# A change to a kernel

A Trainium2 kernel in raw Bass. Each change is traced through the code before it is run; then its result is given, and at the end why.

## The inputs

From the reference program:

~~~python
D_MODEL = 1024
BATCH = 1
SEQ = 256
DEPTH = 2
N_META = 16
D_ATTN = D_MODEL // 2
D_RNN = D_MODEL - D_ATTN
N_HEADS = 8
QK_NOPE = 64
QK_ROPE = 32
QK_HEAD = QK_NOPE + QK_ROPE
V_HEAD = D_ATTN // N_HEADS
Q_LORA = 384
KV_LORA = 256
ROPE_BASE = 10000.0
N_RNN_BLOCKS = 8
RNN_BLOCK = D_RNN // N_RNN_BLOCKS
CONV_W = 4
LRU_C = 8.0
D_FF = 2816
N_EXPERTS = 8
TOP_K = 2
D_FF_EXPERT = 1408
Q_BLOCK = 128
EPS = 1e-6
N_DENSE = (DEPTH + 1) // 2
N_MOE = DEPTH // 2
SPLITS = (Q_LORA, Q_LORA + KV_LORA, Q_LORA + KV_LORA + QK_ROPE, Q_LORA + KV_LORA + QK_ROPE + D_RNN)
D_IN = Q_LORA + KV_LORA + QK_ROPE + 2 * D_RNN
kernel_name = "hymba_mla_rglru_moe_trunk"
~~~

The reference program's inputs, by name, type and shape:

~~~text
x: float32 [1, 256, 1024]
positions: int32 [1, 256]
meta_tokens: float32 [16, 1024]
norm_mix_g: float32 [2, 1024]
w_in: float32 [2, 1024, 1696]
q_norm_g: float32 [2, 384]
w_uq: float32 [2, 384, 768]
kv_norm_g: float32 [2, 256]
w_ukv: float32 [2, 256, 1024]
q_head_g: float32 [2, 96]
k_head_g: float32 [2, 96]
conv_w: float32 [2, 4, 512]
conv_b: float32 [2, 512]
w_a: float32 [2, 8, 64, 64]
b_a: float32 [2, 512]
w_i: float32 [2, 8, 64, 64]
b_i: float32 [2, 512]
lru_lambda: float32 [2, 512]
attn_out_g: float32 [2, 512]
rnn_out_g: float32 [2, 512]
w_out: float32 [2, 1024, 1024]
norm_ffn_g: float32 [2, 1024]
ffn_w_gate: float32 [1, 1024, 2816]
ffn_w_up: float32 [1, 1024, 2816]
ffn_w_down: float32 [1, 2816, 1024]
router_w: float32 [1, 1024, 8]
moe_w_gate: float32 [1, 8, 1024, 1408]
moe_w_up: float32 [1, 8, 1024, 1408]
moe_w_down: float32 [1, 8, 1408, 1024]
~~~

## The kernel

This version passes the check below. Parts that the changes do not touch are left out, as marked.

~~~python
import concourse.bass as bass
from concourse import mybir
from concourse.alu_op_type import AluOpType as ALU
from contextlib import ExitStack, contextmanager
import numpy as np
F32 = mybir.dt.float32
F32R = mybir.dt.float32r
I32 = mybir.dt.int32
U32 = mybir.dt.uint32
ACT = mybir.ActivationFunctionType
AX = mybir.AxisListType
P = 128
D = 1024
KD = D // P
SEQ, NMETA = 256, 16
T = SEQ + NMETA
DEPTH = 2
DH2 = D // 2
CH = DH2 // P
NH, NOPE, ROPE = 8, 64, 32
QKH = NOPE + ROPE
VH = DH2 // NH
QL, KVL = 384, 256
QC, KVC = QL // P, KVL // P
# ... lines 25 to 28 left out
NE, FE = 8, 1408
# ... lines 30 to 32 left out
RAW = 4
# ... lines 34 to 37 left out
HALF_A = 6 * P
HALF_B = FE - HALF_A
# ... lines 40 to 49 left out
C_OWN = C_LATK + 1
# ... lines 51 to 76 left out
ROWS = {}
# ... lines 78 to 84 left out
def columns(inputs):
    c = np.zeros((P, P), np.float32)
    for name, (first, per) in ROWS.items():
        a = inputs["q_head_g" if name == "q_rope_g" else name]
        if name == "q_rope_g":
            c[:, first:first + DEPTH] = np.tile(a[:, NOPE:QKH], (1, P // ROPE)).T
# ... lines 91 to 100 left out
def first_token(l):
    return TILES[tiles(l)[0]][0]
class Block:
    def __init__(self, bank, order, before, per_order=0, per_before=0):
        self.bank, self.order, self.before = bank, order, before
# ... lines 106 to 108 left out
    def emptied(self, i=0):
# ... lines 110 to 112 left out
        self.order, self.before, self.blocks, self.turn = 0, [0] * 8, {}, 0
    def add(self, name, bank=None):
# ... lines 115 to 129 left out
    def link(self, ins):
        ins.then_inc(self.sem, 1)
        self.n += 1
        self.eng.wait_ge(self.sem, self.base + self.n)
# ... lines 134 to 142 left out
PARTS = 4
MIX_SPLIT = 23
# ... lines 145 to 148 left out
W_IN_PIECES = [(0, m * P, P) for m in range(QC)] + [(1, 0, P), (1, P, P), (1, KVL + ROPE - QKH, QKH)]
# ... lines 150 to 163 left out
N_FF = 2 * (FF // GC) + KD
MIX0 = [0, PER_MIX + N_FF]
SPLIT0 = [0, MIX_SPLIT + 2 * N_FF]
# ... lines 167 to 274 left out
def build(nc, ins, out):
# ... lines 276 to 278 left out
    with ExitStack() as ctx:
        def sem(name):
            return ctx.enter_context(nc.semaphore(name))
        def sb(name, shape, dt=F32, to=ctx):
            return to.enter_context(nc.sbuf_tensor(name, shape, dt))
# ... lines 284 to 290 left out
        u32 = sb("u32", [P, KD, T])
# ... lines 292 to 314 left out
        rsb = sb("rsb", [P, T])
# ... lines 316 to 321 left out
        gt = sb("gt", [P, CH, T], to=mixer)
        xc = sb("xc", [P, CH, T], to=mixer)
        ta = sb("ta", [P, CH, T], to=mixer)
# ... lines 325 to 334 left out
        cq = sb("cq", [P, QC, T], to=latent)
# ... lines 336 to 390 left out
        filled = sem("filled")
        emptied = [sem(f"emptied{b}") for b in range(8)]
        x_in = [sem(f"x{n}_in") for n in range(PARTS)]
        first_in = [sem(f"first{n}_in") for n in range(PARTS - 1)]
# ... lines 395 to 411 left out
        squares = sem("squares")
# ... lines 413 to 432 left out
        gsq_done = sem("gsq_done")
        ginner = sem("ginner")
        gtanh = sem("gtanh")
        osq_done = sem("osq_done")
        rnn_done = sem("rnn_done")
# ... lines 438 to 489 left out
        def col(name, l, k=0, rows=slice(0, P)):
            first, per = ROWS[name]
            n = first + l * per + k
            return vec[rows, n:n + 1]
# ... lines 494 to 498 left out
        def bank(b, rows=slice(0, P), cols=slice(0, T)):
            return ps[rows, b.bank, cols]
# ... lines 501 to 552 left out
        def matmul3(pe, dst, w, xs, start, stop, swap=False):
            (wh, wl), (xh, xl) = w, xs
            pe.matmul(dst, wh, xh, start=start, stop=False, skip_group_check=True)
            pe.matmul(dst, wh, xl, start=False, stop=False, skip_group_check=True)
            return pe.matmul(dst, wl, xh, start=False, stop=stop, skip_group_check=True)
# ... lines 558 to 564 left out
        def _(sp):
# ... lines 566 to 570 left out
            def mixer_loads(l):
                pieces = {0: 4, 1: 7, 2: 9, 3: 11, 6: 13, 7: 15, 8: 17, 9: 19, 10: 21, 11: 23}
                for j in range(PER_MIX):
# ... lines 574 to 590 left out
                    if not l and not j:
                        for m in range(PARTS):
                            v = slice(2 * m, 2 * m + 2)
                            if m:
                                sp.dma_start(hT[:, v, :], ins["tokens"][:, v, :]).then_inc(x_in[m], 16)
                            sp.dma_start(slot_of(n, k, c)[:, v, :], src[:, v, :])                              .then_inc(landed[n % RAW] if m == PARTS - 1 else first_in[m], 16)
# ... lines 597 to 601 left out
                    if j == 3:
# ... lines 603 to 606 left out
                        for kind, name in enumerate(("w_a", "w_i")):
                            for s in range(2):
                                r = slice(64 * s, 64 * s + 64)
# ... lines 610 to 634 left out
            def expert_loads(done):
                with sp.Fori(0, NE) as e:
                    for j in range(PER_EXPERT):
                        n = MOE0 + j
                        freed(n, need_lo=MOES0 + 2 * (j - RAW + 1) + EP * (e + done))
                        if j < 8:
                            hf, kind, kk = j // 4, j // 2 % 2, j % 2
                            c0, c = (0, HALF_A) if hf == 0 else (HALF_A, HALF_B)
                            src = eg[kind][bass.ds(e, 1), :, 4 * kk:4 * kk + 4, c0:c0 + c]
# ... lines 644 to 659 left out
        def _(pool):
# ... lines 661 to 673 left out
            r = slice(0, P)
# ... lines 675 to 720 left out
            for l in range(DEPTH):
# ... lines 722 to 727 left out
                own = con[:, C_OWN:C_OWN + NH].rearrange("p (h o) -> p h o", o=1).to_broadcast([P, NH, VH])
                v0 = vt[:, 0, :].rearrange("p (h d) -> p h d", h=NH)
                pool.tensor_tensor(v0, v0, own, ALU.mult).then_inc(v0_done, 1)
# ... lines 731 to 800 left out
        def _(act):
# ... lines 802 to 812 left out
            def split(s, land, src, i=0, chunks=0):
                if land == MIX0[0] and s < PARTS - 1:
# ... lines 815 to 819 left out
                elif s >= SPL:
                    old = [(l, s - SPL - SPLIT0[l]) for l in range(DEPTH) if 0 <= s - SPL - SPLIT0[l] < PARTS - 1]
                    if old:
                        act.wait_ge(part_used, (PARTS - 1) * old[0][0] + old[0][1] + 1)
# ... lines 824 to 826 left out
            def mix(l, *js):
                for j in js:
                    split(SPLIT0[l] + j, *mix_piece(l, j))
            def ff(c, i=0, chunks=0):
                split(FFS0 + c, *ff_piece(c), i, chunks)
            def take(b, dst, func=ACT.Copy, rows=slice(0, P), cols=slice(0, T), done=None, i=0, **kw):
                act.wait_ge(filled, b.ready(i))
                act.activation(dst, bank(b, rows, cols), func, **kw).then_inc(emptied[b.bank], 1)
            def chunk(phase, c, c0, split_it=True):
                act.wait_ge(h_done, KD * phase + c + 1)
                l, g = divmod(phase, 2)
                if split_it:
                    act.activation(uhi[:, c, c0:T], hT[:, c, c0:T], ACT.Copy,
                                   scale=col(("norm_mix_g", "norm_ffn_g")[g], l, c)).then_inc(uhi_done, 1)
                dst = u32 if split_it else qT
                act.activation(dst[:, c, c0:T], hT[:, c, c0:T], ACT.Square).then_inc(nsq_done, 1)
            def root_all(b, dst, n, done):
                act.wait_ge(filled, b.ready())
                act.activation(dst, bank(b), ACT.Sqrt, bias=eps[:, :], scale=1.0 / n).then_inc(emptied[b.bank], 1)
                act.wait_ge(emptied[b.bank], b.before + 1)
                mark().then_inc(done, 1)
            def root_rows(b, rows):
                act.wait_ge(filled, b.ready())
                act.activation(rr[0:rows, :], bank(b, slice(0, rows)), ACT.Sqrt, bias=eps[0:rows, :])\
# ... lines 851 to 853 left out
            def first_high(c):
                act.wait_ge(x_in[c // 2], 16)
                act.activation(uhi[:, c, :], hT[:, c, :], ACT.Copy, scale=col("norm_mix_g", 0, c)).then_inc(uhi_done, 1)
            def first_squares(cs):
                for c in cs:
                    act.activation(u32[:, c, :], hT[:, c, :], ACT.Square).then_inc(nsq_done, 1)
            def tables():
# ... lines 861 to 865 left out
                act.activation(spt[:, 1, :], spt[:, 0, :], ACT.Exp, scale=-1.0).then_inc(splus_e, 1)
# ... lines 867 to 870 left out
            def tokens_high(hf):
                for t in range(2):
                    b = B["ut", t, hf]
                    act.wait_ge(filled, b.ready())
                    v = slice(t * D + hf * 512, t * D + hf * 512 + 512)
                    act.activation(uhi[:, :, :].rearrange("p k t -> p (k t)")[:, v], ps[:, b.bank, :], ACT.Copy)                       .then_inc(tok_hi, 1)
            act.wait_ge(vec_in, 16)
            for m in range(PARTS):
# ... lines 879 to 882 left out
            mix(0, PARTS, PARTS + 1, PARTS + 2)
            for l in range(DEPTH):
                c0 = first_token(l)
                if l:
                    mix(l, 0, 1)
                    chunk(2, KD - 2, 0)
                    chunk(2, KD - 1, 0)
                    mix(l, 2, 3, PARTS, PARTS + 1, PARTS + 2)
                take(B[l, "n1part"], rsb[:, :])
                root_all(B[l, "n1ss"], rsb[:, :], ROPE * D, n1_root)
                for k, (name, c) in enumerate(IN_BLOCKS[:NB - CH]):
                    if (name, c) == ("xr", 2):
                        root_rows(B[l, "latss"], 2 * ROPE)
                    if name == "xr" and c == 0:
                        act.wait_ge(cq_raw, 6 * l + 6)
                        act.activation(u32[:, 0:QC, :], cq[:, :, :], ACT.Square).then_inc(squares, 1)
                        act.activation(u32[:, QC:QC + KVC, :], ckv[:, :, :], ACT.Square).then_inc(squares, 1)
                        act.activation(kr[NOPE:QKH, 2, :], kr[NOPE:QKH, 0, :], ACT.Square).then_inc(krsq_done, 1)
                    mix(l, *later(k))
                    if (name, c) == ("xr", 2):
                        if not l:
                            tables()
                        mark(ACT.Tanh)
                def query_ropes():
                    for j in range(2):
                        b = B[l, "qro", j]
                        act.wait_ge(filled, b.ready())
                        act.activation(ksq[:, 4 + j, :], bank(b), ACT.Copy, scale=col("q_rope_g", l))
                        act.activation(u32[:, 4 + j, :], bank(b), ACT.Square).then_inc(emptied[b.bank], 1)
                def pairs(name, dst, sq, js):
                    for j in js:
                        b = B[l, name, j]
                        act.wait_ge(filled, b.ready())
                        for i in range(2):
                            act.activation(dst[0:NOPE, 2 * j + i, :], bank(b, slice(NOPE * i, NOPE * (i + 1))), ACT.Copy)
                        act.activation(sq[:, j, :], bank(b), ACT.Square).then_inc(emptied[b.bank], 1)
                query_ropes()
                pairs("qn", qT, u32, range(2))
                act.wait_ge(hba_done, 1)
                for name, dst, bias in (("wa", ta, hba), ("wi", tb, hbi)):
                    for c in range(CH):
# ... lines 924 to 926 left out
                        act.activation(dst[:, c, :], bank(b), ACT.Tanh, bias=bias[:, n:n + 1], scale=0.5)\
# ... lines 928 to 931 left out
                def decay_exp():
                    for c in range(CH):
                        n = l * CH + c
                        act.activation(xr[:, c, 0:T], ta[:, c, :], ACT.Exp, bias=nsp4[:, n:n + 1], scale=nsp4[:, n:n + 1])
                    mark().then_inc(decay_done, 1)
                    act.wait_ge(decay_done, l + 1)
                def decay_tanh():
                    for c in range(CH):
                        n = l * CH + c
                        act.activation(ta[:, c, :], ta[:, c, :], ACT.Tanh, bias=sp4[:, n:n + 1], scale=sp4[:, n:n + 1])\
                           .then_inc(th_done, 1)
                def value_block(t):
                    take(B[l, "v", t], vt[:, t, :], cols=slice(0, DH2))
                decay_exp()
                pairs("qn", qT, u32, range(2, NH // 2))
# ... lines 947 to 952 left out
                act.activation(ta[:, :, :], ta[:, :, :], ACT.Sqrt, scale=0.25).then_inc(root_done, 1)
                for t in range(3):
                    value_block(t)
                b = B[l, "qrt"]
                act.wait_ge(filled, b.ready())
                for t in range(3):
                    n = TILES[t][1]
                    heads_at = ps[0:n, b.bank, P * t:P * t + P].rearrange("p (g i) -> p g i", i=ROPE)[:, :, 0:2]
                    q = act.activation(rt[0:n, t, :].rearrange("p (g i) -> p g i", i=2), heads_at, ACT.Copy, scale=QKH ** -0.5)
                q.then_inc(emptied[b.bank], 1)
                mark().then_inc(qscale_done, 1)
                mark(ACT.Exp)
                def gate_square(c):
                    act.wait_ge(gt_done, CH * l + c + 1)
                    act.activation(ta[:, c, :], gt[:, c, :], ACT.Square).then_inc(gsq_done, 1)
                def gate_tanh(c):
                    act.wait_ge(ginner, CH * l + c + 1)
                    act.activation(ta[:, c, :], ta[:, c, :], ACT.Tanh, scale=0.7978845608028654 * 0.044715).then_inc(gtanh, 1)
                def rnn_square(c):
                    act.wait_ge(rnn_done, CH * l + c + 1)
                    act.activation(ta[:, c, :], xc[:, c, :], ACT.Square).then_inc(squares, 1)
                def exponential(t, h):
                    lead, n = TILES[t]
                    keys = lead + n
                    act.activation(scores[t][0:n, h, 0:keys], scores[t][0:n, h, 0:keys], ACT.Exp,
                                   bias=small[0:n, t, 1, h:h + 1], accum_out=small[0:n, t, 2, h:h + 1]).then_inc(exp_done, 1)
                def turned(t, h):
# ... lines 980 to 990 left out
                def rn_high(c):
                    act.wait_ge(rnn_done, CH * l + c + 1)
                    act.activation(rnh[:, c, c0:T], xc[:, c, c0:T], ACT.Copy, scale=col("rnn_out_g", l, c)).then_inc(mixhi, 1)
                def exponentials(t, after=None):
# ... lines 995 to 999 left out
                    for h in range(NH):
                        exponential(t, h)
                        if after is not None:
# ... lines 1003 to 1009 left out
                def out_squares(t):
# ... lines 1011 to 1014 left out
                    act.activation(to, osb_of(t), ACT.Square,
# ... lines 1016 to 1023 left out
                b = B[l, "gt", CH - 1]
# ... lines 1025 to 1062 left out
                for t in tl:
                    if t == 2:
                        take(B[l, "rnbc"], rr[:, c0:T], cols=slice(c0, T))
                    out_high(t)
                for m in range(KD):
# ... lines 1068 to 1075 left out
                    chunk(2 * l + 1, m, c0, split_it=l == 0)
                if l == 0:
# ... lines 1078 to 1080 left out
                    act.activation(rsb[:, :], ps[:, 4, 0:T], ACT.Copy).then_inc(n2_part, 1)
                    act.wait_ge(n2_filled, 2)
                    act.activation(rsb[:, :], ps[:, 4, 0:T], ACT.Sqrt, bias=eps[:, :], scale=1.0 / (ROPE * D)).then_inc(n2_root, 1)
                    def tanh_gate(k):
                        act.wait_ge(gs_done, k)
                        act.activation(tff[:, :, :], gsf[:, :, :], ACT.Tanh, scale=0.5).then_inc(sgff, 1)
# ... lines 1087 to 1109 left out
            for hf in range(2):
                for t in range(2):
                    take(B["ht", t, hf], acc[:, t, hf * 512:hf * 512 + 512], cols=slice(0, 512))
            def experts(p):
# ... lines 1114 to 1120 left out
                def result(e, side, early=False):
# ... lines 1122 to 1125 left out
                    act.activation(ysb[:, side, :], ps[:, 4:6, :].rearrange("p b n -> p (b n)"), ACT.Copy,
                                   scale=slotg[:, side, 0:1]).then_inc(y_done, 1)
                def expert(e, half, gathers, more, first=False):
                    n0 = [base[bk] + XB[bk] * e for bk in range(2)]
                    used = W0 + EP * (e + e0)
                    def sigmoid(hf, width):
                        act.wait_ge(w_used, used + 8 * hf + 4)
                        act.wait_ge(slot_done, e + e0 + 1)
                        act.activation(sg[:, 0:2 * width].rearrange("p (b n) -> p b n", b=2), ps[:, 0:2, 0:width],
                                       ACT.Tanh, scale=slotg[:, half, 1:2]).then_inc(sg_done, 1)
# ... lines 1136 to 1141 left out
                    if not first:
                        result(e - 1, 1 - half, early=isinstance(e, int) and e < 3)
# ... lines 1144 to 1150 left out
                    if gathers is not None:
# ... lines 1152 to 1159 left out
                    if gathers is not None:
# ... lines 1161 to 1179 left out
                for hf in range(2):
# ... lines 1181 to 1184 left out
                    v = slice(hf * 512, hf * 512 + 512)
                    act.activation(ysb[:, 1, v], ps[:, 4 + hf, :], ACT.Copy, scale=slotg[:, 1, 0:1])                       .then_inc(y_done if hf else half_done, 1)
# ... lines 1187 to 1195 left out
        def _(dve):
# ... lines 1197 to 1213 left out
            def mix(l, *js):
                for j in js:
                    lo(SPLIT0[l] + j, *mix_piece(l, j))
# ... lines 1217 to 1225 left out
            def low_chunk(phase, c, c0):
                l, g = divmod(phase, 2)
                dve.wait_ge(uhi_done, KD * phase + c + 1)
                dve.scalar_tensor_tensor(ulo[:, c, c0:T], hT[:, c, c0:T], col(("norm_mix_g", "norm_ffn_g")[g], l, c),
                                         uhi[:, c, c0:T].bitcast(F32), ALU.mult, ALU.subtract).then_inc(ulo_done, 1)
            dve.wait_ge(vec_in, 16)
            for m in range(PARTS):
# ... lines 1233 to 1235 left out
            for m in range(PARTS):
                dve.wait_ge(x_in[m], 16)
            dve.engine_nop().then_inc(h_done, KD)
            mix(0, PARTS, PARTS + 1, PARTS + 2)
            for l in range(DEPTH):
                c0 = first_token(l)
                if l:
                    mix(l, 2, 3, PARTS, PARTS + 1, PARTS + 2)
                dve.wait_ge(n1_root, l + 1)
                dve.reciprocal(rsb[:, :], rsb[:, :]).then_inc(rsb_done, 1)
                dve.wait_ge(rsb_done, 2 * l + 1)
                def scaled(name, c):
                    b = B[l, name, c]
                    r = slice(NOPE, QKH) if name == "kr" else slice(0, P)
# ... lines 1250 to 1256 stand in the diff
                    link(dve.tensor_scalar(xc[:, c, :], xr[:, c, 0:T], cw[0], col("conv_b", l, c), ALU.mult, ALU.add))
                    for j in range(1, CONV):
                        q = dve.scalar_tensor_tensor(xc[:, c, :], xr[:, c, j:j + T], cw[j], xc[:, c, :], ALU.mult, ALU.add)
                        if j < CONV - 1:
                            link(q)
                    q.then_inc(xc_done, 1)
                for k, (name, c) in enumerate(IN_BLOCKS[:NB - CH]):
                    if (name, c) == ("xr", 0):
                        link(dve.memset(xr[:, :, 0:CONV - 1], 0.0))
                    scaled(name, c)
                    if name != "xr":
                        dve.engine_nop().then_inc(cq_raw, 1)
                    if (name, c) == ("xr", CH - 1):
                        for bc, lat, g, cs in (("cqbc", cq, "q_norm_g", QC), ("kvbc", ckv, "kv_norm_g", KVC)):
                            b = B[l, bc]
                            dve.wait_ge(filled, b.ready())
                            for m in range(cs):
                                dve.scalar_tensor_tensor(lat[:, m, :], lat[:, m, :], col(g, l, m), bank(b), ALU.mult,
                                                         ALU.mult).then_inc(lat_done, 1)
                            dve.engine_nop().then_inc(emptied[b.bank], 1)
                    mix(l, *later(k))
                    if (name, c) == ("xr", 0):
                        convolution(0)
                    if (name, c) == ("xr", 1):
                        rows(l, "lat", 2 * ROPE)
                for c in range(1, CH):
                    convolution(c)
                r = slice(NOPE, QKH)
                dve.tensor_scalar(kr[r, 1, :], kr[r, 0, :], col("k_head_g", l, 0, r), None, ALU.mult).then_inc(krg_done, 1)
                def gelu_gate(c):
                    scaled("gt", c)
# ... lines 1288 to 1291 left out
                link(dve.scalar_tensor_tensor(tb[:, :, :], tb[:, :, :], 1.0, xc[:, :, :], ALU.add, ALU.mult))
# ... lines 1293 to 1305 left out
                for j in range(2):
# ... lines 1307 to 1310 left out
                    for i in range(4):
                        g = slice(ROPE * i, ROPE * (i + 1))
                        q = dve.tensor_tensor(qT[r, 4 * j + i, :], ksq[g, 6 + j, :], ksq[g, 4 + j, :], ALU.add)
                    if j == 0:
                        dve.wait_ge(th_done, CH * (l + 1))
                        dve.scalar_tensor_tensor(ta[:, :, :], square, 1.0, ta[:, :, :], ALU.add, ALU.mult).then_inc(s_done, 1)
# ... lines 1317 to 1319 left out
                dve.tensor_tensor(tb[:, :, :], tb[:, :, :], ta[:, :, :], ALU.mult).then_inc(b_done, 1)
                n = slice(0, NOPE)
                for h in range(0, NH, 2):
# ... lines 1323 to 1328 left out
                    two = slice(b.bank, b.bank + 2)
# ... lines 1330 to 1335 left out
                def scan(*cs):
                    for c in cs:
                        dve.tensor_tensor_scan(xc[:, c, :], decay[:, c, :], tb[:, c, :], 0.0, ALU.mult, ALU.add)
# ... lines 1339 to 1354 left out
                def maxima(t):
# ... lines 1356 to 1360 left out
                    for h in range(NH):
                        b = B[l, "s", t, h]
                        dve.wait_ge(filled, b.ready())
                        q = dve.tensor_tensor_reduce(out=scores[t][0:n, h, 0:keys], in0=ps[0:n, b.bank, 0:keys],
                                                     in1=con[0:n, m0:m0 + keys], scale=rt[0:n, t, h:h + 1],
# ... lines 1366 to 1413 left out
                def rn_low(*cs):
                    for c in cs:
                        dve.wait_ge(mixhi, high["rn"] - CH + c + 1)
                        q = dve.scalar_tensor_tensor(rnl[:, c, c0:T], xc[:, c, c0:T], col("rnn_out_g", l, c),
                                                     rnh[:, c, c0:T].bitcast(F32), ALU.mult, ALU.subtract)
                    if CH - 1 in cs:
                        q.then_inc(rnlo, 1)
                def group_sums():
                    b = B[l, "rnpart"]
                    dve.wait_ge(filled, b.ready())
                    dve.tensor_copy(tb[:, 0, c0:T], bank(b, cols=slice(c0, T))).then_inc(emptied[b.bank], 1)
                def rn_variance():
                    b = B[l, "rnvar"]
                    dve.wait_ge(filled, b.ready())
                    if l == 0:
                        dve.tensor_scalar(rnv[0:NMETA, 0:1], ps[0:NMETA, b.bank, 0:1], 1.0 / (ROPE * DH2), EPS, ALU.mult, ALU.add)
                    dve.tensor_scalar(rnv[:, 1:3], ps[:, b.bank, 1:3], 1.0 / (ROPE * DH2), EPS, ALU.mult, ALU.add)\
                       .then_inc(emptied[b.bank], 1)
                def gelu_inner(c):
                    dve.wait_ge(gsq_done, CH * l + c + 1)
                    dve.scalar_tensor_tensor(ta[:, c, :], ta[:, c, :], 1 / 0.044715, gt[:, c, :], ALU.add, ALU.mult)\
                       .then_inc(ginner, 1)
                def gelu_times(c):
                    dve.wait_ge(gtanh, CH * l + c + 1)
                    link(dve.scalar_tensor_tensor(ta[:, c, :], ta[:, c, :], 1.0, gt[:, c, :], ALU.add, ALU.mult))
                    dve.scalar_tensor_tensor(xc[:, c, :], ta[:, c, :], 0.5, xc[:, c, :], ALU.mult, ALU.mult).then_inc(rnn_done, 1)
                for t in tiles(l):
                    maxima(t)
                gelu_inner(0)
                gelu_gate(2)
                scan(1, 2, 3)
                gelu_times(0)
                turned(*((1, 0) if l else (0, META)))
                gelu_gate(3)
                if l:
# ... lines 1449 to 1493 left out
                def tokens_low(t, hf):
                    b = B["ut", t, hf]
                    dve.wait_ge(tok_hi, 2 * hf + t + 1)
                    v = slice(t * D + hf * 512, t * D + hf * 512 + 512)
# ... lines 1498 to 1503 left out
                for m in range(KD):
                    b = B[l, "wo", m]
                    dve.wait_ge(filled, b.ready())
                    dve.tensor_tensor(rsb[:, c0:T], bank(b, cols=slice(c0, T)), rr[:, c0:T], ALU.mult)\
                       .then_inc(emptied[b.bank], 1)
                    dve.wait_ge(emptied[b.bank], b.before + 1)
                    dve.tensor_tensor(hT[:, m, c0:T], hT[:, m, c0:T], rsb[:, c0:T], ALU.add).then_inc(h_done, 1)
                    dve.wait_ge(h_done, KD * (2 * l + 1) + m + 1)
                    if l:
                        dve.tensor_scalar(u32[:, m, c0:T], hT[:, m, c0:T], col("norm_ffn_g", l, m), None, ALU.mult)\
# ... lines 1514 to 1523 left out
                    if l == 0:
                        low_chunk(1, m, c0)
                if l == 0:
                    ff(KD - 1 - SPL)
                    dve.wait_ge(n2_root, 1)
                    dve.reciprocal(rsb[:, :], rsb[:, :]).then_inc(rsb_done, 1)
                    def group(banks, k, gate_at, m, lows):
                        dve.wait_ge(filled, gate_at)
                        for q in range(2):
                            dve.tensor_tensor(gsf[:, q, :], ps[:, banks[q], 0:T], rsb[:, :], ALU.mult)\
# ... lines 1534 to 1560 left out
                    for m in range(KD):
# ... lines 1562 to 1564 left out
                        link(dve.tensor_tensor(gsf[:, m % 2, :], bank(b), rsb[:, :], ALU.mult))
# ... lines 1566 to 1571 left out
                        if m == KD - 2:
                            lo(SPLIT0[1], *mix_piece(1, 0))
                            lo(SPLIT0[1] + 1, *mix_piece(1, 1))
                        low_chunk(2, m, 0)
            def hot(i, p):
                for t in range(2):
                    for half in range(2):
                        e = 2 * i + half
                        q = dve.tensor_scalar(onehot[:, t, half, :], con[:, C_IOTA + P * p:C_IOTA + P * p + P],
# ... lines 1581 to 1624 left out
            def shares():
# ... lines 1626 to 1641 left out
                for j in range(2):
                    scale = rtmp[:, 4, 2 * j:2 * j + 2].rearrange("p (t o) -> p t o", o=1).to_broadcast([P, 2, NE])
                    link(dve.tensor_copy(column(3 + 2 * j), scale))
                    dve.tensor_tensor(column(4 + 2 * j), scale, column(3 + 2 * j).bitcast(F32), ALU.subtract)
# ... lines 1646 to 1654 left out
            def experts(p):
# ... lines 1656 to 1671 left out
                def expert(e, half, hot_next, more, first=False):
# ... lines 1673 to 1681 left out
                    def silu(hf, width):
                        dve.wait_ge(sg_done, 2 * (e + e0) + hf + 1)
                        dve.scalar_tensor_tensor(act1[:, 0:2 * width].rearrange(two, b=2), sg[:, 0:2 * width].rearrange(two, b=2),
                                                 1.0, ps[:, 0:2, 0:width], ALU.add, ALU.mult).then_inc(gate_read, 1)
                    def times_up(hf, width):
                        dve.wait_ge(w_used, used + 8 * hf + 8)
                        dve.wait_ge(gate_read, 2 * (e + e0) + hf + 2)
                        cols = slice(HALF_A * hf, HALF_A * hf + 2 * width)
                        dve.scalar_tensor_tensor(hact[:, cols].rearrange(two, b=2), act1[:, 0:2 * width].rearrange(two, b=2),
                                                 slotg[:, half, 2:3], ps[:, 2:4, 0:width], ALU.mult, ALU.mult)                           .then_inc(hact_done, 1)
                    if first and not p:
                        shares()
                    w(e, p, 3, 4)
                    slots(e, half, n0[0] + 1)
# ... lines 1696 to 1700 left out
                    if hot_next is not None:
# ... lines 1702 to 1738 left out
        def _(pe):
# ... lines 1740 to 1746 left out
            def total_by_groups(bk, src):
                for c in range(KD):
                    g = c % 4
                    q = pe.matmul(ps[ROPE * g:ROPE * (g + 1), bk, 0:T], ones(slice(0, P), ROPE), src[:, c, :],
                                  start=(c < 4), stop=(c >= 4), skip_group_check=True)
                return q
            def total(bk):
                return pe.matmul(ps[:, bk, 0:T], ones(slice(0, P), P), rsb[:, :], start=True, stop=True)
            def spread(bk, row, width=P):
                return pe.matmul(ps[0:width, bk, 0:T], ident[:, row:row + 1].to_broadcast([P, width]), rr[:, :],
# ... lines 1757 to 1759 left out
            def dense_block(b, s, ks, n, c0, x_of, row0=0, start=True, stop=True):
                chunk_ready(s)
                for kk in ks:
                    at = (kk - row0) * n
                    w = (whi[:, s % SPL, at:at + n], wlo[:, s % SPL, at:at + n])
                    q = matmul3(pe, ps[0:n, b.bank, c0:T], w, x_of(kk, slice(c0, T)), start and kk == ks[0], stop and kk == ks[-1])
                return q
            def normed_in(kk, cols):
                return uhi[:, kk, cols], ulo[:, kk, cols]
            def dense_in(kk, cols):
                return ahi[:, kk, cols], alo[:, kk, cols]
            for _ in range(WARM):
                pe.matmul(ps[:, 7, 0:T], rr[:, 0:P], rr[:, :], start=True, stop=True)
            for l in range(DEPTH):
                c0 = first_token(l)
                def query_latents():
                    for part in range(PARTS):
                        s = SPLIT0[l] + part
                        chunk_ready(s)
                        for c in range(QC):
                            b = B[l, "q", c]
                            if part == 0:
                                fill(pe, b)
                            for k in range(2):
                                kk = 2 * part + k
                                if c == 0:
# ... lines 1786 to 1792 stand in the diff
                            q.then_inc(part_used, 1)
                def w_in_block(k):
# ... lines 1795 to 1801 stand in the diff
                        w_in_block(k)
                    if k == QC - 1:
                        b = B[l, "n1part"]
                        fill(pe, b)
                        pe.wait_ge(nsq_done, 2 * KD * l + KD)
                        total_by_groups(b.bank, u32).then_inc(filled, 1)
                    if k == QC:
# ... lines 1809 to 1811 left out
                    if (name, c) == ("xr", 1):
                        b = B[l, "latss"]
                        fill(pe, b)
                        pe.wait_ge(squares, (2 + CH) * l + 2)
                        pe.wait_ge(con_in, 16)
                        for c in range(QC + KVC):
                            k, second = divmod(c, 2)
                            n, at = (KVC, C_LATK) if second else (QC, C_LATQ)
                            q = pe.matmul(ps[ROPE * second:ROPE * (second + 1), b.bank, 0:T], con[:, at:at + ROPE],
                                          u32[:, QC * second + k, :], start=(k == 0), stop=(k == n - 1), skip_group_check=True)
                        q.then_inc(filled, 1)
                    if (name, c) == ("xr", CH - 1):
                        pe.wait_ge(rows_done, ROWS_DONE[l, "lat"])
                        for row, bc in enumerate(("cqbc", "kvbc")):
                            b = B[l, bc]
                            fill(pe, b)
                            spread(b.bank, ROPE * row).then_inc(filled, 1)
                def gate_half(c, half):
                    k = NB - CH + c
                    b = B[l, "gt", c]
# ... lines 1832 to 1838 stand in the diff
                n = MIX0[l] + UQ
                wq = raw[:, n % RAW, 0:QC * NH * QKH].rearrange("p (k c) -> p k c", k=QC)
                pe.wait_ge(landed[n % RAW], 16 * (n // RAW + 1))
                pe.wait_ge(lat_done, 5 * l + 3)
                def query_block(b, heads, at, width):
                    fill(pe, b)
                    for k in range(QC):
                        for i, h in enumerate(heads):
                            c = h * QKH + at
                            q = pe.matmul(bank(b, slice(width * i, width * (i + 1))), wq[:, k, c:c + width], cq[:, k, :],
                                          start=(k == 0), stop=(k == QC - 1), skip_group_check=True)
                    q.then_inc(filled, 1)
                def query_pairs(js):
                    for j in js:
                        query_block(B[l, "qn", j], (2 * j, 2 * j + 1), 0, NOPE)
                for j in range(2):
                    query_block(B[l, "qro", j], range(4 * j, 4 * j + 4), NOPE, ROPE)
                query_pairs(range(2))
                pe.wait_ge(gdiag_in, 64 * (l + 1))
                for kind, name in enumerate(("wa", "wi")):
                    for c in range(CH):
# ... lines 1860 to 1862 left out
                        pe.matmul(bank(b), gdiag[:, kind, c, :], xc[:, c, :], start=True, stop=True).then_inc(filled, 1)
                query_pairs(range(2, NH // 2))
                r = slice(NOPE, QKH)
# ... lines 1866 to 1878 left out
                def key_pairs(js):
                    for j in js:
                        b = B[l, "kn", j]
                        fill(pe, b)
                        for k in range(KVC):
                            for i in range(2):
                                at = (2 * j + i) * (NOPE + VH)
                                q = pe.matmul(bank(b, slice(NOPE * i, NOPE * (i + 1))), wkv[:, k, at:at + NOPE], ckv[:, k, :],
# ... lines 1887 to 1906 left out
                for part in (0, 1, 3, 2):
                    if part == 2:
                        pe.wait_ge(ksq_done, l + 1)
                    for g in range(NH // 2):
                        w, sq = ((con[:, C_PAIR + 2:C_PAIR + 2 + ROPE], u32[:, g, :]),
                                 (con[:, C_QR + g % 2 * 4:C_QR + g % 2 * 4 + ROPE], u32[:, 4 + g // 2, :]),
# ... lines 1913 to 1955 left out
                def squares_by_groups():
                    b = B[l, "rnpart"]
                    fill(pe, b)
                    pe.wait_ge(squares, (2 + CH) * (l + 1))
                    for c in range(CH):
                        q = pe.matmul(ps[ROPE * c:ROPE * (c + 1), b.bank, c0:T], ones(slice(0, P), ROPE), ta[:, c, c0:T],
# ... lines 1962 to 2017 left out
                for what, t in ATTENTION[l]:
                    if what == "scores":
                        score(t)
                    elif what == "gt" and t < 3:
                        gate_half(t, 1)
                    elif what == "gt":
# ... lines 2024 to 2038 left out
                def chosen(c):
# ... lines 2040 to 2051 left out
                    for t in range(2):
# ... lines 2053 to 2056 left out
                        q = pe.transpose(ps[:, b.bank, c % 4 * P:c % 4 * P + P], u32[:, c, lead:lead + n], ident)
# ... lines 2058 to 2060 left out
                for m in halves:
                    b = B[l, "wo", m]
                    fill(pe, b)
                    dense_block(b, SPLIT0[l] + N_IN + m, range(CH, KD), P, c0, mix_in, stop=False)
# ... lines 2065 to 2072 left out
                for m in range(KD):
# ... lines 2074 to 2076 left out
                    dense_block(b, SPLIT0[l] + N_IN + m, range(CH) if m in halves else range(KD), P, c0, mix_in,
# ... lines 2078 to 2082 left out
                else:
                    def group(banks, s, per, i, emp):
# ... lines 2085 to 2087 left out
                        for m, ks in steps:
                            if ks[0] == 0:
                                chunk_ready(s + m, i, per)
                                pe.wait_ge(emptied[banks[m]], emp[m])
                            for kk in ks:
                                if m == 0 and not per:
                                    pe.wait_ge(ulo_done, KD + kk + 1)
                                sl = (s + m) % SPL
                                at = kk * P
                                q = matmul3(pe, ps[:, banks[m], 0:T], (whi[:, sl, at:at + P], wlo[:, sl, at:at + P]),
                                            (uhi[:, kk, :], ulo[:, kk, :]), kk == 0, kk == KD - 1)
                            if ks[-1] < KD - 1:
                                continue
                            q.then_inc(filled, 1)
                            if not per and m == 0:
                                pe.wait_ge(emptied[4], B["ff", 0].before)
                                pe.wait_ge(nsq_done, 2 * KD)
                                total_by_groups(4, u32).then_inc(n2_filled, 1)
# ... lines 2106 to 2113 left out
                    def down(m, hf):
                        b = B["dn", m % 4]
                        k0 = hf * FC // 2
                        return dense_block(b, FFS0 + 44 + 2 * m + hf, range(k0, k0 + FC // 2), P, 0, dense_in, row0=k0,
# ... lines 2118 to 2172 left out
            def experts(p):
# ... lines 2174 to 2191 left out
                def expert(e, half, pair, gathers, first=False):
# ... lines 2193 to 2196 left out
                    def hidden(hf, kind, width, js):
                        for c in js:
# ... lines 2199 to 2203 left out
                            for k in range(2):
                                kk = 2 * c + k
# ... lines 2206 to 2222 left out
                    def down(*js):
                        for j in js:
                            sl = weights(j)
                            c, n = divmod(in_turn(e, j) - 16, 2)
                            for k in range(2 if c == 3 else 3):
                                kk = 3 * c + k
# ... lines 2229 to 2313 left out
~~~

## The check

Each version is built for the chip and then run in the instruction-level simulator with its race detector on. The run must end, and the outputs must be finite and agree with the reference within bounds. A version can fail by a data race, a semaphore race, a deadlock, NaN or inf, wrong values, a read of memory that it has not written, or a refusal by the build. The simulator fills memory that was never written with NaN and refuses most reads of bytes that still belong to an earlier tile. The race detector takes semaphore waits and drains, with what follows from them, as order. Queue order serves between TensorE's matmuls and transposes, except in the row-tile case below; on another engine it does not order a compute instruction's write after an earlier compute instruction's read, whatever the distance. It also counts as data races, when nothing orders them, two engines on one PSUM bank and 32-partition quadrant, reads included; two matmuls from different row tiles of one tiling mode into one bank and quadrant; and two Pool instructions in which different Q7 cores both read or both write the same 16 partitions, the cores being counted from each operand's start partition. A wait on an engine's compute instruction covers its earlier compute instructions. Most reads of SBUF or PSUM bytes last written under another tensor's name are refused, padding included.

## Change 1, to the kernel above

~~~diff
--- before.py
+++ after.py
@@ -1250,7 +1250,13 @@
                     dst = {"q": cq[:, c % QC, :], "kv": ckv[:, c % KVC, :], "kr": kr[r, 0, :], "xr": xr[:, c, CONV - 1:],
                            "gt": gt[:, c, :]}[name]
                     dve.wait_ge(filled, b.ready())
-                    dve.tensor_tensor(dst, bank(b, r), rsb[r, :], ALU.mult).then_inc(emptied[b.bank], 1)
+                    read = bank(b, r)
+                    own = slice(first_token(l), T)
+                    if name in ("q", "gt"):
+                        dst, read = dst[:, own], read[:, own]
+                    else:
+                        own = slice(0, T)
+                    dve.tensor_tensor(dst, read, rsb[r, own], ALU.mult).then_inc(emptied[b.bank], 1)
                     dve.wait_ge(emptied[b.bank], b.before + 1)
                 def convolution(c):
                     cw = [vec[:, ROWS["conv_w"][0] + (l * CONV + j) * CH + c:][:, 0:1] for j in range(CONV)]
@@ -1786,7 +1792,7 @@
                                     pe.wait_ge(ulo_done, 2 * KD * l + kk + 1)
                                 at = k * QL + c * P
                                 w = (whi[:, s % SPL, at:at + P], wlo[:, s % SPL, at:at + P])
-                                q = matmul3(pe, bank(b), w, normed_in(kk, slice(0, T)), kk == 0, kk == KD - 1)
+                                q = matmul3(pe, bank(b)[:, c0:T], w, normed_in(kk, slice(c0, T)), kk == 0, kk == KD - 1)
                             if part == PARTS - 1:
                                 q.then_inc(filled, 1)
                         if part < PARTS - 1:
@@ -1795,7 +1801,8 @@
                     name, c = IN_BLOCKS[k]
                     b = B[l, name, c]
                     fill(pe, b)
-                    dense_block(b, SPLIT0[l] + PARTS - QC + k, range(KD), W_IN_PIECES[k][2], 0, normed_in).then_inc(filled, 1)
+                    first = c0 if name in ("q", "gt") else 0
+                    dense_block(b, SPLIT0[l] + PARTS - QC + k, range(KD), W_IN_PIECES[k][2], first, normed_in).then_inc(filled, 1)
                 query_latents()
                 for k, (name, c) in enumerate(IN_BLOCKS[:NB - CH]):
                     if k >= QC:
@@ -1832,7 +1839,7 @@
                     ks = range(half * KD // 2, (half + 1) * KD // 2)
                     if half == 0:
                         fill(pe, b)
-                    q = dense_block(b, SPLIT0[l] + PARTS - QC + k, ks, W_IN_PIECES[k][2], 0, normed_in, start=half == 0, stop=half == 1)
+                    q = dense_block(b, SPLIT0[l] + PARTS - QC + k, ks, W_IN_PIECES[k][2], c0, normed_in, start=half == 0, stop=half == 1)
                     if half:
                         q.then_inc(filled, 1)
                 w_in_block(NB - CH)
~~~

### Trace

1. The hunks in order.
- Hunk 1, `scaled` on DVE: for names "q" and "gt" the PSUM read, the destination (`cq[:, c % QC, :]`, `gt[:, c, :]`) and `rsb` are cut to columns `first_token(l):T`. Other names keep `0:T`. The `emptied[b.bank]` increment and the wait after it stay.
- Hunk 2, `query_latents` on PE: `matmul3` writes `bank(b)[:, c0:T]` from `uhi`/`ulo` columns `c0:T`.
- Hunk 3, `w_in_block`: `dense_block` starts at `c0` for "q" and "gt", else at 0.
- Hunk 4, `gate_half`: `dense_block` starts at `c0`.

2. The value of `c0`. `first_token(l)` returns `TILES[tiles(l)[0]][0]`; `TILES` and `tiles` are left out. The printed lines fix the values: `T = 256 + 16 = 272`, three tiles (`for t in range(3)`), `rn_variance` handles `rnv[0:NMETA, 0:1]` only `if l == 0`, and `turned(*((1, 0) if l else (0, META)))` starts layer 1 at tile 1. So tile 0 is the 16 meta tokens, `c0 = 0` in layer 0 and `c0 = 16` in layer 1. Layer 0 slices to `0:272`, the old pattern. Layer 1 slices to `16:272`, 256 columns.

3. Semaphore counts. No instruction is added or removed. `filled`, `emptied[...]`, `part_used`, `cq_raw` and the wait `pe.wait_ge(ulo_done, 2 * KD * l + kk + 1)` (values 1 to 8 in layer 0, 17 to 24 in layer 1) keep their increments and targets. Every narrowed access is a subset of an old access at the same place in its queue, so no new pair of accesses exists for the race detector and no wait can newly stall.

4. Operand legality. `bank(b)[:, 16:272]` is fp32 starting 64 bytes into the bank and ending at byte 1088, inside one 2 KiB bank and 4-byte aligned. The moving width 256 is at most 512 and even. The DVE `tensor_tensor` has one PSUM input and one SBUF input, all three operands 128 partitions by 256 columns. For "kr", `rsb[r, own]` is `rsb[64:96, 0:272]`, as before. `dense_block` writes `ps[0:n, b.bank, c0:T]` from `x_of(kk, slice(c0, T))`, so output and moving widths match. The build has nothing to refuse here.

5. Accumulation. In `query_latents` layer 1, each `c` in 0..2 has its own block `B[l, "q", c]`. `kk = 0` carries `start=True` on the first of three matmuls, and `kk = 1..7` accumulate over the same columns 16..271. The Trainium skill (PSUM — Partial Sum Buffer) states that a start clears the written-bits of the whole bank on the written quadrants, not the data, and warns of two open groups in one bank. The grouping by bank is unchanged, and columns 0..15 of these banks simply keep old data. Does anyone read them? The consumer is `scaled`, which now reads `read[:, own]` with the same 16:272. For "gt", `gate_half` half 0 (`kk` 0..3, start) and half 1 (`kk` 4..7, stop) both use `c0`. The code after `b = B[l, "gt", CH - 1]` on ACT is left out.

6. `cq` columns 0..15 in layer 1 are no longer written by `scaled`, yet three readers keep full width:
- `act.activation(u32[:, 0:QC, :], cq[:, :, :], ACT.Square)`
- `dve.scalar_tensor_tensor(lat[:, m, :], lat[:, m, :], col(g, l, m), bank(b), ...)`
- `pe.matmul(..., wq[:, k, c:c + width], cq[:, k, :], ...)`

Who last wrote those bytes under the name `cq`? Layer 0: `scaled("q", c)` over 0:272, then the in-place normalisation. The read is legal only if no other tensor wrote that address range in between.

7. Does another tensor share the bytes? `cq = sb("cq", [P, QC, T], to=latent)` and `gt = sb("gt", [P, CH, T], to=mixer)` do not use the default `to=ctx`, while `u32` and `rsb` do. They sit on separate stacks named for a phase, and such a stack frees its space when closed. The lines that close `latent` and `mixer` and allocate the later tensors (336 to 390) are left out. The printed code shows what runs between layer 0's mixer and layer 1's: the dense feed-forward, with `act.activation(tff[:, :, :], gsf[:, :, :], ACT.Tanh, scale=0.5)`, `dve.tensor_tensor(gsf[:, q, :], ps[:, banks[q], 0:T], rsb[:, :], ALU.mult)` and the hidden state `ahi`/`alo` read by `dense_in`. Between layer 0's latent phase and layer 1's, attention also writes `scores[t]`. `cq` is dead once `query_pairs(range(2, NH // 2))` has run, and its stack is a separate one from `mixer`, which serves only to release it earlier.

8. Sizes support that reading. One score tile holds 8 heads by up to 272 keys, 8704 bytes per partition in fp32; `cq` is 3 × 272 × 4 = 3264 bytes, `gt` 4352 bytes. `ahi` and `alo` hold 22 chunks each, 23936 bytes apiece at four bytes. These phase tensors are each larger than what they would replace, so an overlay covers whole rows, columns 0..15 of each chunk included. A total against the SBUF limit cannot be formed from the printed lines.

9. Following it through layer 1. ACT runs `act.wait_ge(cq_raw, 6 * l + 6)`, value 12, met after DVE's three "q", two "kv" and one "kr" blocks. It then squares `cq[:, :, :]`. Bytes 0..63 of each of the three chunks were written in the old code by `scaled` just before; now their last writer is whichever later-phase tensor took the space of `latent`. The check refuses most reads of bytes last written under another tensor's name. This is the first full-width read of a narrowed buffer.

10. `gt` repeats the pattern later in layer 1. `gate_square` reads `gt[:, c, :]`, and `gelu_inner` and `gelu_times` read it too, all 272 columns, while `scaled("gt", c)` writes 16:272. Columns 0..15 date from layer 0 or from a feed-forward tensor placed over the closed `mixer` space.

11. Values, should the bytes still be `cq`'s and `gt`'s own. Stale `cq` columns are finite normalised numbers. The `latss` sums, `spread` and the query matmuls work per token column, so only the meta tokens' queries change, and layer 1 scores only `tiles(l)`. Stale `gt` columns change `xc[:, c, 0:16]` after the scan, and `rn_high`, `rn_low` and `squares_by_groups` read `c0:T`. Keys, values and `xr` keep full width through `first = c0 if name in ("q", "gt") else 0`. The output would then be unchanged.

12. Weighing. Counts, legality and accumulation close. What stands is that layer 1 reads 16 columns of `cq` and `gt` that it no longer writes, and both tensors are printed as allocated on phase stacks, with other phases writing in between. The first fault met should be the ACT square of `cq[:, :, :]` in layer 1, refused as another tensor's bytes on every schedule; the `gt` reads rank second. A pass needs both spaces to be unshared. The forecast is a refused read.

Verdict before the run: it reads memory that it has not written, or goes out of bounds (chance of passing: 12 in 100).

### Result

The version read memory that it had not written, or went out of bounds.

~~~text
RuntimeError: Attempt to read data for sbuf tensor cq (id: 50) accessed memory that's potentially conflicting with
  - pT (line 283, 
~~~

## Trying a fix

Step 9 found it: the refused read names `cq` (id 50), and `pT` is its unnamed "later-phase tensor"; the message is cut after "line 283". Full-width readers need defined bytes in columns 0 to 15. Filling them in `scaled` also serves step 10's `gt` and any left-out reader.

~~~diff
--- before.py
+++ after.py
@@ -1254,4 +1254,6 @@
                     own = slice(first_token(l), T)
                     if name in ("q", "gt"):
+                        if own.start:
+                            dve.memset(dst[:, 0:own.start], 1.0)
                         dst, read = dst[:, own], read[:, own]
                     else:
~~~

Each memset stands after the same `filled` wait as the old full-width write, so its order against earlier users of the bytes is unchanged. The later `emptied`, `cq_raw` and gate waits cover it, and no count moves. The value 1.0 keeps the unused meta-token queries finite and nonzero. The narrowed products stay. The remaining risk is a left-out reader of PSUM columns 0 to 15, such as after `B[l, "gt", CH - 1]` on ACT; a pass is likely. Chance of passing: 84 in 100.

The patched version passed the check.

The run confirms that writing the skipped columns before the full-width reads satisfies the check; no run tested `gt` alone, and the patched version was not run on a chip. The try's claim that the gate waits cover the memset of `gt` rests on left-out lines, since the increment of `gt_done` is not printed; that the meta-token queries go unused in layer 1 also rests on left-out lines, those of `score`. The patch cures the fault and adds no wait. It gives up a little of the change: in layer 1, likely the only layer where `own.start` is nonzero, each narrowed block gains a `memset`, and its readers stay full width.

## Why change 1 failed

The rule comes from the check's description: most reads of bytes last written under another tensor's name are refused. In the original kernel the full-width `dve.tensor_tensor(dst, bank(b, r), rsb[r, :], ALU.mult)` rewrote all columns of `cq` first and so protected its readers. Harm on a chip is unsettled. The printed matmuls keep token columns apart. `gelu_times` would carry leftover `gt` bytes into `xc` columns 0 to 15, but `rn_high`, `rn_low` and, through `ta`, `squares_by_groups` read from `c0` on. What `score` reads of the queries is left out.

The trace in hindsight. Step 9 decided it, on step 6's list of full-width `cq` readers. Step 2's `c0 = 16` was inferred with `TILES` left out; steps 7 and 8 inferred the overlay with the allocation lines left out, and the shapes and element size of `ahi` and `alo` in step 8 are not printed. Step 8's "so an overlay covers whole rows" does not follow: a larger tensor may overlap only part of a smaller one, and where each is placed is not printed. The message settles that `cq`'s space is shared, with a tensor the trace did not name among its candidates. The patched version writes `gt`'s skipped columns as well, so step 10's sharing of `gt` and step 11's unchanged output with stale bytes remain not run.

To carry over. When a change narrows what is written into a tensor whose space another tensor may also use, as on a stack such as `to=latent`, list every reader of that tensor. Check that none reads a skipped byte unless that byte was last written under the tensor's own name.
